# Two-layer backbone: mLSTM and attention mixers followed by routed experts

A Trainium2 kernel in Tile, and a series of changes to it. Each change is traced through the code, then its result is given.

For each of two layers, `mixers` runs an mLSTM branch and two attention branches over 512 tokens and merges them, and `moe` routes the tokens to 32 experts. Projections split fp32 operands into a float32r high and low part, and `mm3` accumulates three products in a PSUM bank. Weights stream through `wraw`, `whi` and `wlo`; large activations live in the slab tags `h`, `mg`, `qkv` and `y`; work tiles come from `t2` and `a2`, all with fixed slot counts. Modulation chunks wait in the list `mods` and are computed between projections, while expert weights are fetched ahead through the rotating list `slot_tags`. Data dependencies and slot releases order the engines, since no explicit semaphore is written in the printed code.

## The inputs

The reference program's inputs, by name, type and shape:

~~~text
x: float32 [1, 256, 1024]
c: float32 [1, 1024]
ctx: float32 [1, 256, 1024]
c_ctx: float32 [1024]
w_mod: float32 [2, 1024, 6144]
b_mod: float32 [2, 6144]
g_norm: float32 [2, 2, 1024]
w_in: float32 [2, 1024, 7440]
b_merge: float32 [2, 3, 1024]
g_qk: float32 [2, 4, 64]
rpb: float32 [2, 8, 15, 31]
b_mlstm: float32 [2, 2, 2, 4]
g_ml: float32 [2, 512]
w_branch: float32 [2, 3, 512, 1024]
w_out: float32 [2, 1024, 1024]
w_group: float32 [2, 1024, 4]
b_group: float32 [2, 4]
w_router: float32 [2, 1024, 32]
b_router: float32 [2, 32]
w_gate_up: float32 [2, 32, 1024, 512]
w_down: float32 [2, 32, 256, 1024]
~~~

## The kernel

This version passes the check below. Parts that the changes do not touch are left out, as marked.

~~~python
from contextlib import ExitStack
import numpy as np
import concourse.bass as bass
import concourse.tile as tile
from concourse import mybir
from concourse._compat import with_exitstack
from concourse.masks import make_identity
F32 = mybir.dt.float32
F32R = mybir.dt.float32r
BF16 = mybir.dt.bfloat16
I32 = mybir.dt.int32
AF = mybir.ActivationFunctionType
ALU = mybir.AluOpType
AX = mybir.AxisListType
PSUM = bass.MemoryType.PSUM
DEPTH = 2
D = 1024
LAT = 256
CTX = 256
N = LAT + CTX
KT = D // 128
EPS = 1e-6
NEG = -1e30
E_NUM = 32
DE = 256
CAP = 32
PTB = 3
A_ORDER = (0, 4, 1, 5, 2, 6, 3, 7)
class Slabs:
    def __init__(self, tiles, per):
        self.tiles, self.per = tiles, per
    def __getitem__(self, k):
        return self.tiles[k // self.per][:, k % self.per]
@with_exitstack
def tile_backbone(ctx: ExitStack, tc: tile.TileContext, T, out):
    nc = tc.nc
    const = ctx.enter_context(tc.tile_pool(name="const", bufs=1))
    slab = ctx.enter_context(tc.tile_pool(name="slab", bufs=1))
    wp = ctx.enter_context(tc.tile_pool(name="wp", bufs=1))
    tp = ctx.enter_context(tc.tile_pool(name="tp", bufs=1))
    ps = ctx.enter_context(tc.tile_pool(name="ps", bufs=1, space=PSUM))
    cnt = [0]
    def nm(p):
        cnt[0] += 1
        return f"{p}_{cnt[0]}"
    SB = {"h": 4, "mg": 2, "qkv": 6, "y": 3}
    def s8(tag, shape, dtype=F32):
        n = int(np.prod(shape))
        assert n <= 2048
        t = slab.tile([128, 2048], dtype, tag=tag, name=nm(tag), bufs=SB[tag])
        v = t[:, :n]
        if len(shape) == 2:
            v = v.rearrange("p (a b) -> p a b", b=shape[1])
        elif len(shape) == 3:
            v = v.rearrange("p (a b c) -> p a b c", b=shape[1], c=shape[2])
        return v
    def t2(shape, dtype=F32, tag="t2", bufs=4):
        return tp.tile([128] + list(shape), dtype, tag=tag, name=nm(tag), bufs=bufs)
    def bank(tag, bufs):
        return ps.tile([128, 512], F32, tag=tag, name=nm(tag), bufs=bufs)
    def pmm():
        return bank("mm", 4)
    def pat():
        return bank("at", 2)
    def ptr():
        return bank("tr", 1)
# ... lines 67 to 78 left out
    def pao():
        return bank("ao", 1)
    def a2(shape, dtype=F32):
        return t2(shape, dtype, tag="a2", bufs=4)
    stream = ["p"]
    def small(shape, dtype=F32, tag=None, bufs=1):
# ... lines 85 to 91 left out
        t = tp.tile([128, w], dtype, tag=tag, name=nm(tag), bufs=bufs)
# ... lines 93 to 99 left out
    def cst(name, shape, dtype=F32):
        t = const.tile([128] + list(shape), dtype, name="c_" + name, tag="c_" + name)
        ctile[name] = t
        return t
# ... lines 104 to 107 left out
    def load(name, shape, src, eng=None):
        t = cst(name, shape)
        (eng or nc.gpsimd).dma_start(t, src)
        return t
# ... lines 112 to 114 left out
    X = [None]
    def load_x(src, tag, nt, eng=nc.scalar):
        X[0] = slabs(tag, nt)
        n = X[0].per
        for i, t in enumerate(X[0].tiles):
            eng.dma_start(t, src[:, n * i:n * i + n, :nt])
# ... lines 121 to 158 left out
    WB = 3
    def wraw(src, shape):
        t = wp.tile([128, 2048], F32, tag="wraw", name=nm("wraw"), bufs=WB)
        v = t[:, :shape[0] * shape[1]].rearrange("p (a b) -> p a b", b=shape[1])
        nc.sync.dma_start(v, src)
        return v
    def wsplit(w, shape):
        his, los = [], []
        pieces = []
        for t in (w if isinstance(w, list) else [w]):
            n = t.shape[1]
            hk = max(m for m in (4, 2, 1) if m * shape[1] <= 1024 and n % m == 0)
            pieces += [t[:, i:i + hk] for i in range(0, n, hk)]
        for src in pieces:
            hi = wp.tile([128, 1024], F32R, tag="whi", name=nm("whi"), bufs=3)
            lo = wp.tile([128, 1024], F32R, tag="wlo", name=nm("wlo"), bufs=3)
            n = hk * shape[1]
            hv = hi[:, :n].rearrange("p (a b) -> p a b", b=shape[1])
            lv = lo[:, :n].rearrange("p (a b) -> p a b", b=shape[1])
            nc.scalar.copy(hv, src)
            nc.vector.tensor_sub(lv, src, hv.bitcast(F32))
            his.append(hv)
            los.append(lv)
        return Slabs(his, hk), Slabs(los, hk)
    modT = [cst(f"modT{l}", [48, 2]) for l in range(DEPTH)]
    def mod_chunk(l, m, acc=pmm, w=None):
        if w is None:
            w = wraw(T["wmod"][l, m], [KT, 256])
# ... lines 187 to 202 left out
    mods = [(0, m) for m in range(8, 24)] + [(1, m) for m in first] + [(1, m) for m in range(8, 24)]
    def mod_fill(n, acc=pmm, stop=0):
        for _ in range(n):
            if len(mods) > stop:
                mod_chunk(*mods.pop(0), acc)
    class Stats:
        def __init__(self, nt, split=True):
            self.nt, self.n, self.split, self.last = nt, 0, split, None
            self.acc = t2([512], tag="acc", bufs=1)
        def step(self, xk, pool=True):
# ... lines 213 to 223 left out
            self.n += 1
        def cols(self, p):
            ntt = self.nt // 128
            for i, src in enumerate((self.acc, self.last)[:1 + self.split]):
# ... lines 228 to 237 left out
        def rows(self, r, tag="a2", bufs=4):
            nt = self.nt
            p = pao()
            for t in range(nt // 128):
                nc.tensor.matmul(
                    p[:, 128 * t:128 * t + 128], lhsT=r[:, t:t + 1].to_broadcast([128, 128]), rhs=ident,
                    start=True, stop=True)
            rb = t2([512], tag=tag, bufs=bufs)
            nc.scalar.copy(rb[:, :nt], p[:, :nt])
            return rb
    def norm_scale(l, which, ks):
        part = 0 if which == 0 else 3
        n = ks.stop - ks.start
        A = small([n, 2])
        o = 8 * (part + 1)
        nc.vector.tensor_scalar(A, modT[l][:, o + ks.start:o + ks.stop], 1.0, None, op0=ALU.add)
        nc.vector.tensor_tensor(
            out=A, in0=A, in1=gnorm[:, l, which, ks].unsqueeze(2).to_broadcast([128, n, 2]), op=ALU.mult)
        return A
    def modulate(l, which, k, A, dst, xk, r, nt):
# ... lines 258 to 260 left out
        for v_ in range(nt // 256):
# ... lines 262 to 265 left out
            else:
                nc.vector.tensor_scalar(dst[:, c], xn[:, c], A[:, v_:v_ + 1], sh, op0=ALU.mult, op1=ALU.add)
    def mm3(out_, lh, ll, rh, rl, first, last):
        nc.tensor.matmul(out_, lhsT=lh, rhs=rh, start=first, stop=False)
        nc.tensor.matmul(out_, lhsT=lh, rhs=rl, start=False, stop=False)
        nc.tensor.matmul(out_, lhsT=ll, rhs=rh, start=False, stop=last)
    def s8pair(tag, nq):
        if nq == N:
            return s8(tag, [4, N], F32R), s8(tag, [4, N], F32R)
        t = s8(tag, [2, 4, nq], F32R)
        return t[:, 0], t[:, 1]
    def slabs(tag, nq, dtype=F32):
        per = 2048 // nq
        return Slabs([s8(tag, [per, nq], dtype) for _ in range(KT // per)], per)
    def split_psum(hi, lo, p):
        nc.scalar.copy(hi, p)
        nc.vector.tensor_sub(lo, p, hi.bitcast(F32))
    def prep(src):
        return wsplit(wraw(src, [KT, 256]), [KT, 256])
    def mixers(l, need_ctx, xsrc, stats):
# ... lines 286 to 288 left out
        def scaled(ks, A=None):
            A = norm_scale(l, 0, slice(ks[0], ks[-1] + 1)) if A is None else A
            for k in ks:
                for v_ in range(2):
                    c, a = slice(256 * v_, 256 * v_ + 256), A[:, k - ks[0], v_:v_ + 1]
                    nc.scalar.activation(h0[k][:, c], x[k][:, c], AF.Copy, scale=a)
                    nc.vector.scalar_tensor_tensor(
                        l0[k][:, c], x[k][:, c], a, h0[k][:, c].bitcast(F32), op0=ALU.mult, op1=ALU.subtract)
        def shifted(ks, A=None):
            A = norm_scale(l, 0, slice(ks[0], ks[-1] + 1)) if A is None else A
            for k in ks:
                hk = t2([512])
                modulate(l, 0, k, A[:, k - ks[0]], hk, x[k], r, N)
                nc.scalar.copy(hh[k], hk)
                nc.vector.tensor_sub(hl[k], hk, hh[k].bitcast(F32))
        spad = small([48], tag="spad", bufs=1)
        def shift_parts(ks):
            nc.vector.tensor_copy(
                spad[:, 2 * ks.start:2 * ks.stop].rearrange("p (k v) -> p k v", v=2), modT[l][:, ks.start:ks.stop])
            if ks.stop == KT:
                for c in (16, 32):
                    nc.vector.tensor_copy(spad[:, c:c + 16], spad[:, 0:16])
# ... lines 311 to 326 left out
        def full_norm():
            return (Slabs([s8("h", [4, N], F32R) for _ in range(2)], 4) for _ in range(2))
        if l == 0:
            def mod_w(m, tag):
                w = s8(tag, [KT, 256]) if tag else wraw(T["wmod"][0, m], [KT, 256])
                if tag:
                    nc.sync.dma_start(w, T["wmod"][0, m])
                return w
            def split(w, hi, lo):
                for i in range(0, KT, 2):
                    h, o = (t.tiles[i // t.per][:, i % t.per:i % t.per + 2] for t in (hi, lo))
                    nc.scalar.copy(h, w[:, i:i + 2])
                    nc.vector.tensor_sub(o, w[:, i:i + 2], h.bitcast(F32))
                return hi, lo
            X[0] = x = slabs("mg", N)
            def load_x2(i):
                nc.sync.dma_start(x.tiles[i // 2][:, 2 * (i % 2):2 * (i % 2) + 2], T["xT"][:, 2 * i:2 * i + 2])
            wm = {4: mod_w(4, "h")}
            w0 = wraw(win[12], [KT, 256])
            load_x2(0)
            wm[5] = mod_w(5, "h")
            load_x2(1)
            w1 = wraw(win[13], [KT, 256])
            load_x2(2)
            wm[6] = mod_w(6, "h")
            load_x2(3)
            wm[7] = mod_w(7, "h")
            h0 = Slabs([s8("qkv", [4, N], F32R) for _ in range(2)], 4)
            l0 = Slabs([s8("qkv", [4, N], F32R) for _ in range(2)], 4)
            stats = Stats(N, False)
            mod_chunk(0, 4, pat, wm[4])
            pre_w = [split(w0, Slabs([s8("qkv", [KT, 256], F32R)], KT), Slabs([
                tp.tile([128, 4, 256], F32R, tag="PT", name=nm("wl"), bufs=PTB) for _ in range(2)], 4))]
            for j in range(4):
# ... lines 361 to 363 left out
                if j == 1:
                    pre_w.append(split(w1, Slabs([s8("y", [KT, 256], F32R)], KT),
                                       Slabs([s8("y", [KT, 256], F32R)], KT)))
                for k in (2 * j, 2 * j + 1):
                    stats.step(x[k], False)
            r = stats.rows(stats.cols(pao()), "acc", 1)
            hh, hl = full_norm()
            for j in range(4):
                mod_chunk(0, j, pat, mod_w(j, None))
                shift_parts(slice(2 * j, 2 * j + 2))
                shifted((2 * j, 2 * j + 1))
            for c in range(len(pre_w)):
                shift_share(c, pre_w[c])
        else:
            x = X[0]
            h0 = Slabs([s8("qkv", [4, N], F32R) for _ in range(2)], 4)
            l0 = Slabs([s8("qkv", [4, N], F32R) for _ in range(2)], 4)
            shift_parts(slice(0, KT))
            w, A = lead.pop()
            pre_w = [w]
            scaled(range(KT), A)
            r = stats.rows(stats.cols(pao()), "acc", 1)
            shift_share(0, pre_w[0])
            hh, hl = full_norm()
            shifted(range(KT), A)
        rope = t2([2, 2, 32])
# ... lines 390 to 392 left out
        ropet = tp.tile([128, 2, 2, 4, 32], F32, tag="ropet", name=nm("ropet"), bufs=1)
        for a in range(2):
            for j in range(4):
                g = gqkb[:, a, 32 * (j // 2):32 * (j // 2) + 32]
                nc.gpsimd.tensor_tensor(
                    out=ropet[:, :, a, j, :], in0=rope[:, :, j % 2, :],
                    in1=g.unsqueeze(1).to_broadcast([128, 2, 32]), op=ALU.mult)
        def proj_t(src, ntt, wid=256):
            if wid == 256:
                wh, wl = prep(src)
            else:
                wh, wl = wsplit([wraw(src[:, 4 * i:4 * i + 4], [4, wid]) for i in range(2)], [KT, wid])
            if wid == 256:
                banks = [pmm() for _ in range(ntt // 2)]
                views = [banks[t // 2][:, 256 * (t % 2):256 * (t % 2) + 256] for t in range(ntt)]
            else:
                banks = [pmm() for _ in range(ntt)]
                views = [b[:, :wid] for b in banks]
            for k in range(KT):
                for t in range(ntt):
                    c = slice(128 * t, 128 * t + 128)
                    mm3(views[t], hh[k][:, c], hl[k][:, c], wh[k], wl[k], k == 0 and (wid != 256 or t % 2 == 0), k == KT - 1 and (wid != 256 or t % 2 == 1))
            mod_fill(1, stop=16 + 2 if l == 0 else 0)
            flush()
            return banks, views
        def proj_f(src, nt, use, hh=hh, hl=hl):
            wh, wl = src if isinstance(src, tuple) else prep(src)
            pp = [pmm() for _ in range(2)]
            for k in range(KT):
                for i in range(2):
                    c = slice(128 * i, 128 * i + 128)
                    mm3(pp[i][:, :nt], wh[k][:, c], wl[k][:, c], hh[k][:, :nt], hl[k][:, :nt], k == 0, k == KT - 1)
            for i in range(2):
                use(i, pp[i][:, :nt])
            mod_fill(1, stop=16 + 2 if l == 0 else 0)
        def qknorm(pv, H, is_q):
            sq = t2([512])
            sqv = sq[:, :2 * H * 64].rearrange("p (t h d) -> p t h d", t=2, d=64)
            nc.scalar.activation(sqv, pv, AF.Square)
            st = small([2 * H])
            nc.vector.tensor_reduce(
                st.rearrange("p (t h) -> p t h", t=2), sqv, axis=AX.X, op=ALU.add)
            v = small([2 * H])
            if is_q:
                nc.vector.tensor_scalar(v, st, 64.0 * EPS, None, op0=ALU.add)
            else:
                nc.vector.tensor_scalar(v, st, 1.0 / 64, EPS, op0=ALU.mult, op1=ALU.add)
# ... lines 440 to 451 left out
            def tb(j):
                return ropet[:, :, a, j, :].unsqueeze(2).to_broadcast([128, 2, H, 32])
# ... lines 454 to 461 left out
        def to_T(parts, H, dst, gain, lat_gain):
            for p in range(H // 2):
                q = pmm()
                for t in range(2 * len(parts)):
                    src = parts[t // 2][:, t % 2, 2 * p:2 * p + 2, :].rearrange("p h d -> p (h d)")
# ... lines 467 to 470 left out
                else:
                    nc.scalar.copy(dst(p)[:, :256], q[:, :256])
                    if n > 256:
                        nc.scalar.activation(dst(p)[:, 256:], q[:, 256:n], AF.Copy, scale=gain)
        def qk_chunk(banks, H, cols, a, is_q, dst, rope_lat):
            parts = []
            for b, bk in enumerate(banks):
                pv = bk.rearrange("p (t c) -> p t c", t=2)[:, :, cols].rearrange("p t (h d) -> p t h d", d=64)
                x = qknorm(pv, H, is_q)
                if b == 0 and rope_lat:
                    x = do_rope(x, H, a)
                parts.append(x)
            later.append(lambda: to_T(parts, H, dst, gqkT[:, l, a:a + 1], not rope_lat))
        later = []
        def flush():
            while later:
                later.pop(0)()
        def attention(qT, kTv, vof, bias, yh, yl):
            def part(p, o, lat):
                k0, nkt = (0, 4) if lat else (2, 2)
                q0, nk = 128 * k0, 128 * nkt
                for qt in range(2):
                    PT = tp.tile([128, 2, 4, 128], F32, tag="PT", name=nm("PT"), bufs=PTB)
                    q = slice(q0 + 128 * qt, q0 + 128 * qt + 128)
                    S = [pat()[:, :nk] for _ in range(2)]
                    for hf in range(2):
                        rows = slice(64 * hf, 64 * hf + 64)
                        nc.tensor.matmul(S[hf], lhsT=qT[rows, p, q], rhs=kTv(p)[rows, q0:N], start=True, stop=True)
                    if lat and bias is not None:
# ... lines 500 to 505 left out
                    if lat:
                        P = [a2([512]) for _ in range(2)]
                    else:
                        P = a2([512])
                        P = [P[:, 0:256], P[:, 256:512]]
# ... lines 511 to 535 left out
        def gate(br, f, dst, p):
            nc.scalar.activation(dst, p, AF.Tanh, bias=hbm[:, l, br, f:f + 1], scale=0.5)
        def gates(br):
            G = slabs("qkv", nq)
            for c in range(4):
                proj_f(win[16 + 4 * br + c], nq, lambda i, p: gate(br, 2 * c + i, G[2 * c + i], p))
            return G
        def merge(br, yh, yl, G=None):
            for c in range(4):
                wb = wsplit(wraw(T["wbr"][l, br, c], [4, 256]), [4, 256])
                def branch(i, g):
                    f = 2 * c + i
                    bp = pmm()
                    cc = slice(128 * i, 128 * i + 128)
                    for k in range(4):
                        mm3(bp[:, :nq], wb[0][k][:, cc], wb[1][k][:, cc], yh[:, k, :nq], yl[:, k, :nq], k == 0, k == 3)
                    if br == 2:
                        if f == 0:
                            merged.append(slabs("mg", nq))
                        nc.vector.scalar_tensor_tensor(
                            merged[0][f][:, :nq], g[:, :nq], 1.0, bp[:, :nq], op0=ALU.add, op1=ALU.mult)
                    else:
                        nc.vector.scalar_tensor_tensor(
                            g[:, :nq], g[:, :nq], 1.0, bp[:, :nq], op0=ALU.add, op1=ALU.mult)
                        nc.gpsimd.tensor_tensor(
                            out=merged[0][f][:, :nq], in0=merged[0][f][:, :nq], in1=g[:, :nq], op=ALU.add)
                def use(i, p):
                    g = t2([512])
                    gate(br, 2 * c + i, g[:, :nq], p)
                    branch(i, g)
                if G is None:
                    proj_f(win[16 + 4 * br + c], nq, use)
                else:
                    for i in range(2):
                        branch(i, G[2 * c + i])
        kTM = s8("qkv", [4, N])
        qTM = s8("qkv", [4, N])
        shares = []
        def use_k(f, p, early):
            if not early:
                nc.scalar.activation(kTM[:, f], p, AF.Copy, scale=128 ** -0.5)
                return
            nc.vector.scalar_tensor_tensor(kTM[:, f], p, 128 ** -0.5, r, op0=ALU.mult, op1=ALU.mult)
            shares.append(f)
        for c in range(2):
            if c < len(pre_w):
                proj_f(pre_w[c], N, lambda i, p: use_k(2 * c + i, p, True), h0, l0)
            else:
                proj_f(win[12 + c], N, lambda i, p: use_k(2 * c + i, p, False))
        for c in range(2):
            proj_f(win[10 + c], nq, lambda i, p: nc.scalar.copy(qTM[:, 2 * c + i, :nq], p))
        for f in shares:
            for v_ in range(2):
                c = slice(256 * v_, 256 * v_ + 256)
                nc.vector.tensor_scalar(kTM[:, f, c], kTM[:, f, c], shb[:, f, v_:v_ + 1], None, op0=ALU.add)
        vM = s8("qkv", [4, 512])
        banks, views = proj_t(T["winp"][l], 4, 272)
        pre = small([4, 16], tag="pre", bufs=1)
        for t in range(4):
            nc.vector.tensor_copy(vM[:, t, 0:256], views[t][:, 0:256])
            nc.vector.tensor_tensor(out=pre[:, t], in0=views[t][:, 256:272], in1=bml[:, l], op=ALU.add)
        banks, views = proj_t(win[9], 4)
        for b in range(2):
            nc.vector.tensor_copy(vM[:, 2 * b:2 * b + 2, 256:512], banks[b].rearrange("p (t c) -> p t c", t=2))
        stream[0] = "a"
        prv = pre.rearrange("p t (d g h) -> p t d g h", d=2, g=2)
# ... lines 602 to 611 left out
        parts = tp.tile([128, 4, 2, 3, 4], BF16, tag="lfp", name=nm("lfp"), bufs=1)
# ... lines 613 to 635 left out
        G = small([4, 8], tag="G", bufs=1)
        Gv = G.rearrange("p t (d h) -> p t d h", d=2)
        nc.vector.tensor_sub(Gv, prv[:, :, :, 0, :], Bcv)
        yt = s8("mg", [4, N])
        nG = [None] * 4
        mc = [None] * 4
        ssq = [None] * 4
        def gate_rows(h):
            nG[h] = tp.tile([128, 2, 512], F32, tag="PT", name=nm("nG"), bufs=PTB)
# ... lines 645 to 655 left out
        def scan_tiles(h, lat):
# ... lines 657 to 659 left out
            W = s8(("y", "y", "mg")[unit[0] % 3], [2, 2, 512])
# ... lines 661 to 678 left out
            for j in range(2):
                t = tb + j
                S = pat() if lat else Sb[:, 256 * j:256 * j + 256]
# ... lines 682 to 694 left out
            for j in range(2):
                P = W[:, j, 0, :nk]
                nc.vector.tensor_scalar(P, P, rd[:, j, 0:1], None, op0=ALU.mult)
                nc.vector.scalar_tensor_tensor(P, W[:, j, 1, :nk], rd[:, j, 1:2], P, op0=ALU.mult, op1=ALU.add)
                PT = a2([512])
# ... lines 700 to 712 left out
        def head_rms(h):
            vv = small([4], tag="vv", bufs=2)
            nc.vector.tensor_scalar(vv[:, :ntq], ssq[h][:, :ntq], 1.0 / 128, EPS, op0=ALU.mult, op1=ALU.add)
            hr[h] = small([4], tag="hr", bufs=2)
            nc.gpsimd.tensor_tensor(out=hr[h][:, :ntq], in0=vv[:, :ntq], in1=powm[:, :ntq], op=ALU.pow)
        def head_norm(h):
            yv = yt[:, h, :nq].rearrange("p (t f) -> p t f", f=128)
            nc.vector.tensor_tensor(
                out=yv, in0=yv, in1=hr[h][:, :ntq].unsqueeze(2).to_broadcast([128, ntq, 128]), op=ALU.mult)
            transposed(
                yv, yt[:, h, :nq], lambda dst, q: nc.scalar.activation(dst, q, AF.Copy, scale=hgml[:, l, h:h + 1]))
# ... lines 724 to 737 left out
        vA = t2([4, 128], tag="kva", bufs=2)
        banks, views = proj_t(win[0], 4)
        for b in range(2):
            nc.vector.tensor_copy(
                vA[:, 2 * b:2 * b + 2], banks[b].rearrange("p (t c) -> p t c", t=2)[:, :, 128:256])
        qk_chunk(banks, 2, slice(0, 128), 1, False, lambda p: kTA, True)
        qTA = s8("qkv", [4, N])
        for c in range(2):
            banks, views = proj_t(win[1 + c], ntq)
            qk_chunk(banks, 4, slice(0, 256), 0, True, lambda p, c=c: qTA[:, 2 * c + p], True)
        kTB = s8("qkv", [4, N])
        for c in range(2):
            banks, views = proj_t(win[3 + c], 4)
            qk_chunk(banks, 4, slice(0, 256), 3, False, lambda p, c=c: kTB[:, 2 * c + p], False)
        vB = s8("qkv", [4, 512])
        for c in range(2):
            banks, views = proj_t(win[5 + c], 4)
            for b in range(2):
                nc.vector.tensor_copy(
                    vB[:, 2 * b:2 * b + 2, 256 * c:256 * c + 256], banks[b].rearrange("p (t c) -> p t c", t=2))
        qTB = s8("qkv", [4, N])
        for c in range(2):
            banks, views = proj_t(win[7 + c], ntq)
            qk_chunk(banks, 4, slice(0, 256), 2, True, lambda p, c=c: qTB[:, 2 * c + p], False)
        flush()
        yhA, ylA = s8pair("qkv", nq)
        stream[0] = "a"
        attention(
# ... lines 766 to 768 left out
        def use_o(h, p):
            o = t2([512])
            nc.scalar.activation(o[:, :nq], p, AF.Tanh, bias=0.0, scale=0.5)
            nc.vector.scalar_tensor_tensor(
                o[:, :nq], o[:, :nq], 1.0, yt[:, h, :nq], op0=ALU.add, op1=ALU.mult)
            split_psum(yhM[:, h, :nq], ylM[:, h, :nq], o[:, :nq])
# ... lines 775 to 780 left out
        def bias(p, qt):
            b = biases[bi[0] % len(biases)]
            bi[0] += 1
            nc.sync.dma_start(b, T["rpb"][l, p, qt])
            nc.gpsimd.tensor_tensor(out=b, in0=b, in1=cmask.unsqueeze(1).to_broadcast([128, 8, 64]), op=ALU.add)
            return b.rearrange("p (h j) c -> p h (j c)", h=2)
# ... lines 787 to 793 left out
        if not need_ctx:
            for c, tag in enumerate(['y', 'qkv']):
                w0.append(s8(tag, [KT, 256]))
                nc.sync.dma_start(w0[-1], T["wout"][l, c])
        merge(1, yh, yl, gates(1))
        load_x(xsrc, "qkv", nq)
        xT = X[0]
        mh = slabs("h", nq, F32R)
# ... lines 802 to 805 left out
                ml[k][:, :nq], merged[0][k][:, :nq], 0.5, mh[k][:, :nq].bitcast(F32), op0=ALU.mult, op1=ALU.subtract)
        rt = Router(l, nq)
        st = Stats(nq)
        for c in range(4):
            wh, wl = wsplit(w0[c], [KT, 256]) if c < len(w0) else prep(T["wout"][l, c])
            for i in range(2):
                f = 2 * c + i
                p = pmm()
                cc = slice(128 * i, 128 * i + 128)
                for k in range(KT):
                    mm3(p[:, :nq], wh[k][:, cc], wl[k][:, cc], mh[k][:, :nq], ml[k][:, :nq], k == 0, k == KT - 1)
                for v_ in range(nq // 256):
                    s = slice(256 * v_, 256 * v_ + 256)
                    nc.vector.scalar_tensor_tensor(
                        xT[f][:, s], p[:, s], modT[l][:, 16 + f, v_:v_ + 1], xT[f][:, s], op0=ALU.mult, op1=ALU.add)
                st.step(xT[f])
                rt.step(xT[f], f)
        start_fetch(l, nq)
        return st, rt
    fetched, slot_tags, lead = {}, [], []
    NQ = E_NUM // 4
    def start_fetch(l, nt):
        fetched.clear()
        if nt == N:
            slot_tags[:] = ["qkv"] * 4 + ["wraw"] * 3
            fetch_up(l, 0, range(4))
        else:
            slot_tags[:] = ["qkv"] * 4 + ["mg", "y"] + ["qkv"] + ["h"] * 2 + ["wraw"] * 2 + ["mg", "wraw"] + ["whi", "wlo"] * 3
            fetch_up(l, 0)
            fetch_up(l, 1)
            fetch_down(l, 0)
    def fetch_slot(src):
        def slot(k):
            tag = slot_tags.pop(0)
            if tag not in ("mg", "y"):
                slot_tags.append(tag)
            if tag not in ("wraw", "whi", "wlo"):
                return s8(tag, [k, 512])
            t = wp.tile([128, k * 512], F32R if tag != "wraw" else F32, tag=tag, name=nm(tag), bufs=WB)
            return (t.bitcast(F32) if tag != "wraw" else t).rearrange("p (a b) -> p a b", b=512)
        h = 2 if slot_tags[0] in ("whi", "wlo") else 1
        w = Slabs([slot(4 // h) for _ in range(h)], 4 // h)
        for i, t in enumerate(w.tiles):
            nc.sync.dma_start(t, src[:, w.per * i:w.per * i + w.per])
        return w
    def fetch_up(l, q, ks=range(KT)):
        if q < NQ:
            fetched.setdefault(("up", q), []).extend(fetch_slot(T["wgu"][l, q, k]) for k in ks)
    def fetch_down(l, q):
        if q < NQ:
            fetched["down", q] = [[fetch_slot(T["wdn"][l, q, cc, kk]) for kk in range(2)] for cc in range(2)]
    class Router:
        def __init__(self, l, nt):
            self.l, self.nt, self.ps = l, nt, pat()
            mt = tp.tile([128, 4, 256], F32, tag="PT", name=nm("mt"), bufs=PTB).rearrange("p a b -> p (a b)")
# ... lines 861 to 864 left out
            self.lg = mt[:, 0:144].rearrange("p (t e) -> p t e", e=36)
            self.A = norm_scale(l, 1, slice(0, KT))
            self.c = mt[:, 864:936].rearrange("p (v e) -> p v e", e=36)
            self.wA = []
            cp = pat()
            for v_ in range(nt // 256):
                wa = mt[:, 288 * (v_ + 1):288 * (v_ + 2)].rearrange("p (k e) -> p k e", e=36)
                nc.vector.tensor_tensor(
                    out=wa, in0=w, in1=self.A[:, :, v_:v_ + 1].to_broadcast([128, KT, 36]), op=ALU.mult)
                self.wA.append(wa)
                for k in range(KT):
                    nc.tensor.matmul(
# ... lines 877 to 879 left out
        def step(self, xk, k):
            ntt = self.nt // 128
            for t in range(ntt):
                nc.tensor.matmul(
                    self.ps[:, 36 * t:36 * t + 36], lhsT=xk[:, 128 * t:128 * t + 128], rhs=self.wA[t // 2][:, k],
                    start=(k == 0 and t == 0), stop=(k == KT - 1 and t == ntt - 1))
        def finish(self, st):
            ntt = self.nt // 128
            r = self.r = st.cols(self.ps[:, 256:256 + 2 * ntt])
            lg = self.lg[:, :ntt]
            nc.vector.tensor_tensor(
                out=lg, in0=self.ps[:, :36 * ntt].rearrange("p (t e) -> p t e", e=36),
                in1=r.unsqueeze(2).to_broadcast([128, ntt, 36]), op=ALU.mult)
            for v_ in range(self.nt // 256):
                c = slice(2 * v_, 2 * v_ + 2)
                nc.vector.tensor_tensor(
                    out=lg[:, c], in0=lg[:, c], in1=self.c[:, v_:v_ + 1].to_broadcast([128, 2, 36]), op=ALU.add)
# ... lines 897 to 908 left out
    def moe(l, nt, st, rt):
# ... lines 910 to 913 left out
        if l == 0:
            mod_fill(5)
            fetch_up(l, 0, range(4, KT))
            fetch_up(l, 1)
# ... lines 918 to 939 left out
        sel = tp.tile([128, 4, 32], BF16, tag="sel", name=nm("sel"), bufs=1)
# ... lines 941 to 950 left out
        mt = tp.tile([128, 4, 256], F32, tag="PT", name=nm("mt"), bufs=PTB).rearrange("p a b -> p (a b)")
# ... lines 952 to 974 left out
        whi = tp.tile([128, 4, 32], F32R, tag="hn", name=nm("dwh"), bufs=1)
# ... lines 976 to 982 left out
        rwT = tp.tile([128, 512], F32R, tag="ropet", name=nm("rwT"), bufs=1)
# ... lines 984 to 988 left out
        mi = tp.tile([1, 8], I32, tag="mi", name=nm("mi"), bufs=1)
# ... lines 990 to 1030 left out
        def emit(f):
            nc.sync.dma_start(out[:, f:f + 2], xT.tiles[0][:, f:f + 2])
        def one_hots(o):
            if nt == N:
                t_ = wp.tile([128, 1024], F32R, tag="whi", name=nm("whi"), bufs=3)
            else:
                t_ = tp.tile([128, 1024], F32R, tag="PT", name=nm("S"), bufs=PTB)
            S = t_[:, :256 * ntt].rearrange("p (t e s) -> p t e s", t=ntt, e=8)
            for j in range(ntt):
                nc.vector.tensor_tensor(
                    out=S[:, j], in0=rw[:, j, 64 + 8 * o:72 + 8 * o].unsqueeze(2).to_broadcast([128, 8, CAP]),
                    in1=iotas.unsqueeze(1).to_broadcast([128, 8, CAP]), op=ALU.is_equal)
            return t_[:, :256 * ntt].rearrange("p (v t n) -> p v t n", t=2, n=256)
        def gather(S, v_, xe, k2):
            p = pmm()
            for k in (2 * k2, 2 * k2 + 1):
                for t in range(2):
                    for part, ht in enumerate((hth, htl)):
                        nc.tensor.matmul(
                            p[:, 256 * (k % 2):256 * (k % 2) + 256],
                            lhsT=ht[v_][:, t, 128 * k:128 * k + 128], rhs=S[:, v_, t],
                            start=(t == 0 and part == 0), stop=(t == 1 and part == 1))
            nc.scalar.copy(xe[:, 2 * k2:2 * k2 + 2], p.rearrange("p (k n) -> p k n", k=2))
        whs = tp.tile([128, 16], F32, tag="whs", name=nm("whs"), bufs=1)
        def scatter_mats(q):
# ... lines 1056 to 1058 left out
            if nt == N:
                C = wp.tile([128, 1024], F32R, tag="wlo", name=nm("wlo"), bufs=3)
            else:
                C = t2([512], F32R)
# ... lines 1063 to 1074 left out
        def gate_up(q, xe, gps, ks=range(KT)):
            for k in ks:
                w = fetched["up", q][k]
                for v_ in range(ns):
                    for e in range(4):
                        s0 = 128 * (q % 2) + CAP * e
                        nc.tensor.matmul(
                            gps[v_][CAP * e:CAP * e + CAP], lhsT=xe[v_][:, k, s0:s0 + CAP], rhs=w[e],
                            start=(k == 0), stop=(k == KT - 1))
        def swiglu(q, v_, gp):
            th = a2([512])
            nc.scalar.activation(th[:, 0:256], gp[:, 0:256], AF.Tanh, bias=0.0, scale=0.5)
            nc.vector.scalar_tensor_tensor(
                th[:, 0:256], th[:, 0:256], 1.0, gp[:, 0:256], op0=ALU.add, op1=ALU.mult)
            nc.vector.scalar_tensor_tensor(
                th[:, 256:512], th[:, 0:256], whs[:, 2 * q + v_:2 * q + v_ + 1], gp[:, 256:512],
                op0=ALU.mult, op1=ALU.mult)
            ths[q, v_] = th
        def act_T(q):
            p = ptr()
            for v_ in range(ns):
                for i in range(2):
                    c = 256 * v_ + 128 * i
                    nc.tensor.transpose(p[:, c:c + 128], ths[q, v_][:, 256 + 128 * i:384 + 128 * i], ident)
            aT = t2([ns, 2, 128], tag="kva", bufs=2)
            nc.scalar.copy(aT, p[:, 0:nt].rearrange("p (v a b) -> p v a b", v=ns, a=2))
            return aT
# ... lines 1102 to 1115 left out
        S = one_hots(0)
# ... lines 1117 to 1124 left out
        for q in range(NQ):
            o = q // 2
            if q % 2 == 0 and o < 3:
                S = one_hots(o + 1)
# ... lines 1129 to 1151 left out
        if l == 0:
            lead.append((prep(T["win"][1, 12]), norm_scale(1, 0, slice(0, KT))))
            for _ in range(5):
                w = s8("qkv", [KT, 256])
                nc.sync.dma_start(w, T["wmod"][mods[0]])
                mod_chunk(*mods.pop(0), pat, w)
        top = nc.values_load(mi[0:1, 0:1], min_val=0, max_val=2048,
                             skip_runtime_bounds_check_because="the key is 1024 + a rank below 512, or a rank")
        with tc.If(top >= 1024 + CAP):
# ... lines 1161 to 1164 left out
            nc.vector.tensor_copy(ec, iota32)
            hT = Slabs([s8("mg", [4, N]) for _ in range(2)], 4)
            for t in range(ntt):
                for k in range(KT):
                    q = ptr()
                    c = slice(128 * k, 128 * k + 128)
                    nc.tensor.matmul(q[:, :128], lhsT=hth[t // 2][:, t % 2, c].bitcast(F32), rhs=ident, start=True, stop=False)
                    nc.tensor.matmul(q[:, :128], lhsT=htl[t // 2][:, t % 2, c].bitcast(F32), rhs=ident, start=False, stop=True)
                    nc.vector.tensor_copy(hT[k][:, 128 * t:128 * t + 128], q[:, :128])
            with tc.For_i(0, NQ, 1) as q4:
                for e in range(4):
                    g0, g1 = (wraw(
                        T["wgu"][l, bass.ds(q4, 1), 4 * hf:4 * hf + 4, :, e].rearrange("o k p n -> p (o k) n"), [4, 512])
                        for hf in range(2))
                    w0 = wraw(T["wdn"][l, bass.ds(q4, 1), :, :, :, e].rearrange("o c k p n -> p (o c k) n"), [4, 512])
                    wq = small([32])
                    nc.vector.tensor_scalar(wq, ec, 0.0, 0.5, op0=ALU.is_equal, op1=ALU.mult)
# ... lines 1182 to 1204 left out
                    for f in range(KT):
                        p = pmm()
                        for kk in range(2):
                            nc.tensor.matmul(
                                p[:, :nt], lhsT=w0[:, 2 * (f // 4) + kk, 128 * (f % 4):128 * (f % 4) + 128], rhs=aT[:, kk, :nt],
                                start=(kk == 0), stop=(kk == 1))
                        for v_ in range(nt // 256):
                            c = slice(256 * v_, 256 * v_ + 256)
                            nc.vector.scalar_tensor_tensor(
                                xT[f][:, c], p[:, c], modT[l][:, 40 + f, v_:v_ + 1], xT[f][:, c], op0=ALU.mult, op1=ALU.add)
# ... lines 1215 to 1224 left out
    sp = ctx.enter_context(tc.tile_pool(name="spill", bufs=1, space=bass.MemoryType.DRAM))
    xs = sp.tile([128, KT, N], F32, name="xs")
# ... lines 1227 to 1230 left out
def _pack(inputs):
    a = {k: np.asarray(v) for k, v in inputs.items()}
    P = 128
    def kmaj(w):
        return np.ascontiguousarray(w.reshape(w.shape[0] // P, P, w.shape[1]).transpose(1, 0, 2))
    T = {}
    tok = np.concatenate([a["x"][0], a["ctx"][0]], axis=0)
    T["xT"] = kmaj(tok.T)
    T["cT"] = kmaj(np.stack([a["c"][0], a["c_ctx"]], axis=1))
    T["bmod"] = np.ascontiguousarray(a["b_mod"].reshape(DEPTH, 48, P).transpose(2, 0, 1))
    T["gnorm"] = np.ascontiguousarray(a["g_norm"].reshape(DEPTH, 2, KT, P).transpose(3, 0, 1, 2))
    T["bmerge"] = np.ascontiguousarray(a["b_merge"].reshape(DEPTH, 3, KT, P).transpose(3, 0, 1, 2))
    T["gml"] = np.ascontiguousarray(a["g_ml"].reshape(DEPTH, 4, P).transpose(2, 0, 1))
    T["gqkT"] = np.ascontiguousarray(np.concatenate([a["g_qk"], a["g_qk"]], axis=2).transpose(2, 0, 1))
    T["gqkb"] = np.ascontiguousarray(a["g_qk"][:, 0:2])
    T["bml"] = np.ascontiguousarray(a["b_mlstm"].reshape(DEPTH, 16))
    c = np.arange(64)
    dc = np.clip(c[None] - c[:, None] + 15, 0, 30)
    rpb = a["rpb"][:, :, :, dc].transpose(0, 1, 3, 2, 4)
    rpb = np.stack([np.concatenate([rpb[:, :, :, 7 - r:11 - r] for r in (2 * qt, 2 * qt + 1)], axis=2)
                    for qt in range(2)], axis=2)
    T["rpb"] = np.ascontiguousarray(
        rpb.reshape(DEPTH, 4, 2, 2, P, 4, 64).transpose(0, 1, 3, 4, 2, 5, 6).reshape(DEPTH, 4, 2, P, 8, 64))
    T["wmod"] = np.ascontiguousarray(
        a["w_mod"].reshape(DEPTH, KT, P, 24, 256).transpose(0, 3, 2, 1, 4))
    w = a["w_in"]
    aq = np.concatenate([np.arange(64 * h, 64 * h + 64) for h in A_ORDER])
    cols = np.concatenate([
        np.arange(512, 768), aq, np.arange(1280, 2304), np.arange(768, 1280),
        np.arange(3328 + 256, 3840), np.arange(2304, 3328), np.arange(3840, 4352), np.arange(4368, 7440)])
    assert len(cols) == 28 * 256
    T["win"] = np.ascontiguousarray(
        w[:, :, cols].reshape(DEPTH, KT, P, 28, 256).transpose(0, 3, 2, 1, 4))
    pc = np.concatenate([np.arange(3328, 3328 + 256), np.arange(4352, 4368)])
    T["winp"] = np.ascontiguousarray(w[:, :, pc].reshape(DEPTH, KT, P, 272).transpose(0, 2, 1, 3))
    wb = a["w_branch"].copy()
    wb[:, 0] = a["w_branch"][:, 0][:, aq]
    T["wbr"] = np.ascontiguousarray(wb.reshape(DEPTH, 3, 4, P, 4, 256).transpose(0, 1, 4, 3, 2, 5))
    T["wout"] = np.ascontiguousarray(a["w_out"].reshape(DEPTH, KT, P, 4, 256).transpose(0, 3, 2, 1, 4))
    T["wr"] = np.ascontiguousarray(
        np.concatenate([a["w_group"], a["w_router"]], axis=2).reshape(DEPTH, KT, P, 36).transpose(0, 2, 1, 3))
    T["br"] = np.ascontiguousarray(np.concatenate([a["b_group"], a["b_router"]], axis=1))
    T["wgu"] = np.ascontiguousarray(
        a["w_gate_up"].reshape(DEPTH, 8, 4, KT, P, 512).transpose(0, 1, 3, 4, 2, 5))
    T["wdn"] = np.ascontiguousarray(
        a["w_down"].reshape(DEPTH, 8, 4, 2, P, 2, 512).transpose(0, 1, 5, 3, 4, 2, 6))
    T.update(_constants())
    return T
def _constants():
    C = {}
    t = np.arange(LAT)
    row, col = (t // 64).astype(np.float32), (t % 64).astype(np.float32)
    inv = np.float32(10000.0) ** (-np.arange(16, dtype=np.float32) / np.float32(16))
    ang = np.concatenate([row[:, None] * inv, col[:, None] * inv], axis=-1).astype(np.float32)
    cs = np.stack([np.cos(ang), np.sin(ang)], axis=1).astype(np.float32)
    C["rope"] = np.ascontiguousarray(cs.reshape(2, 128, 2, 32).transpose(1, 0, 2, 3))
    c = np.arange(64)
    st = np.clip(c - 8, 0, 48)
# ... lines 1289 to 1293 left out
    for qt in range(2):
        q = np.arange(128) + 128 * qt
        mm[qt, 0] = np.where(s[None] <= q[:, None], 0.0, -NEG)
        mm[qt, 1] = np.where(s[None] >= q[:, None], 0.0, -NEG)
    C["mmask"] = np.ascontiguousarray(mm.transpose(2, 0, 1, 3)).astype(mybir.dt.np(BF16))
    p = np.arange(128)
    C["tri"] = np.ascontiguousarray(np.stack(
        [(p[:, None] <= p[None]), (p[:, None] >= p[None]), (p[:, None] % 32 == p[None]), (p[:, None] < p[None])],
        axis=1).astype(np.float32))
    C["iotas"] = np.tile(np.arange(CAP, dtype=np.float32) + 1024, (128, 1))
    C["iota32"] = np.tile(np.arange(32, dtype=np.float32), (128, 1))
    C["iota8"] = np.tile(np.arange(8, dtype=np.float32), (128, 1))
    C["iotap"] = (np.arange(128) % CAP + 1024).astype(np.float32).reshape(128, 1)
    return C
def kernel(**inputs):
# ... lines 1309 to 1312 left out
    T = {
        n: nc.dram_tensor("in_" + n, v.shape, mybir.dt.from_np(v.dtype), kind="ExternalInput").ap()
        for n, v in arrays.items()
    }
    out = nc.dram_tensor("out_x", (128, KT, LAT), F32, kind="ExternalOutput").ap()
# ... lines 1318 to 1320 left out
    y = np.asarray(r.results[0]["out_x"])
    return np.ascontiguousarray(y.transpose(2, 1, 0).reshape(1, LAT, D))
~~~

## The check

Each version is built for the chip and then run in the instruction-level simulator with its race detector on. The run must end, and the outputs must be finite and agree with the reference within bounds. A version can fail by a data race (a PSUM bank conflict among them), a semaphore race, a deadlock, NaN or inf, wrong values, a read of memory that it has not written, or a refusal by the build. The simulator fills memory that was never written with NaN and refuses most reads of bytes that still belong to an earlier tile. Tile gives a tile its slot at its first write; tiles of one tag take their slots in the order in which the code first writes them, while other ready work may be reordered; a deadlock over slots is found when the kernel is built.

## Change 1, to the kernel above

~~~diff
--- before.py
+++ after.py
@@ -825,7 +825,6 @@
     fetched, slot_tags, lead = {}, [], []
     NQ = E_NUM // 4
     def start_fetch(l, nt):
-        fetched.clear()
         if nt == N:
             slot_tags[:] = ["qkv"] * 4 + ["wraw"] * 3
             fetch_up(l, 0, range(4))
~~~

The change removes `fetched.clear()` from `start_fetch`, so that the dictionary `fetched` is carried over from layer 0 to layer 1. Two things are to be checked: whether `fetched["up", q][k]` in layer 1's `gate_up` names a tile that layer 1 fetched, and whether each `fetched["down", q]` is replaced by layer 1's `fetch_down` before it is read.

Layer 0 leaves eight tiles under each `("up", q)`. In layer 1, `setdefault(("up", q), []).extend(...)` finds that list and appends at indices 8 to 15, while `gate_up` reads `fetched["up", q][k]` for `k` from 0 to 7. Layer 1's matmuls thus name layer 0's tiles, and a tile's slot comes back only after all its accesses.

For 512 tokens `slot_tags` rotates four `qkv` and three `wraw`. `X` holds two of the six `qkv` slots; the fetches `k` = 0 to 3 take the other four, and `k` = 4 to 6 take all three of `wraw`. The fetch for `k` = 7 wants `qkv` again, so an earlier weight tile must be released. That release awaits layer 1's `gate_up`, which needs layer 0's finished tokens, which need layer 0's `gate_up(0)` with `k` = 7. The circle is closed.

`fetched["down", q] = ...` is an assignment, so any old value would be replaced there. Reading layer 0's `up` weights would also give wrong values, but the deadlock is met first, at the build.

Verdict: it deadlocks.

Result: the version deadlocked.

~~~text
DeadlockException: Deadlock detected!
Tile qkv_1072_6087 (needed by I-6088, InstDMACopy from kernel.py::848) is waiting for a slot of tag 'qkv' of pool 'slab' (bufs=6); all of that tag's slots are held by qkv_1002_5610, qkv_1003_5611, qkv_1048_5972, qkv_1049_5974, qkv_1050_5976, qkv_1051_5978.
Tile wraw_1076_6095 (needed by I-6096, InstDMACopy from kernel.py::848) is waiting for a slot of tag 'wraw' of pool 'wp' (bufs=3); all of that tag's slots are held by wraw_1069_6081, wraw_1070_6083, wraw_1071_6085.
Tile ao_1260_7018 (needed by I-7019, InstMatmult from kernel.py::1067) is waiting for a slot of tag 'ao' of pool 'ps' (bufs=1); all of that tag's slots are held by ao_1259_7015.
[cut]
~~~

## Change 2, to the kernel above

~~~diff
--- before.py
+++ after.py
@@ -413,8 +413,19 @@
                     c = slice(128 * t, 128 * t + 128)
                     mm3(views[t], hh[k][:, c], hl[k][:, c], wh[k], wl[k], k == 0 and (wid != 256 or t % 2 == 0), k == KT - 1 and (wid != 256 or t % 2 == 1))
             mod_fill(1, stop=16 + 2 if l == 0 else 0)
-            flush()
             return banks, views
+        def proj_w(i, ntt):
+            banks = [pmm() for _ in range(ntt)]
+            for half in range(2):
+                wh, wl = wsplit(wraw(T["winw"][l, i, half], [4, 512]), [4, 512])
+                for kp in range(2):
+                    for t in range(ntt):
+                        c = slice(128 * t, 128 * t + 128)
+                        for j in (2 * kp, 2 * kp + 1):
+                            k = 4 * half + j
+                            mm3(banks[t], hh[k][:, c], hl[k][:, c], wh[j], wl[j], k == 0, k == KT - 1)
+            mod_fill(2, stop=16 + 2 if l == 0 else 0)
+            return banks
         def proj_f(src, nt, use, hh=hh, hl=hl):
             wh, wl = src if isinstance(src, tuple) else prep(src)
             pp = [pmm() for _ in range(2)]
@@ -1261,6 +1272,8 @@
     assert len(cols) == 28 * 256
     T["win"] = np.ascontiguousarray(
         w[:, :, cols].reshape(DEPTH, KT, P, 28, 256).transpose(0, 3, 2, 1, 4))
+    T["winw"] = np.ascontiguousarray(
+        w[:, :, cols[256:256 * 9]].reshape(DEPTH, 2, 4, P, 4, 512).transpose(0, 4, 1, 3, 2, 5))
     pc = np.concatenate([np.arange(3328, 3328 + 256), np.arange(4352, 4368)])
     T["winp"] = np.ascontiguousarray(w[:, :, pc].reshape(DEPTH, KT, P, 272).transpose(0, 2, 1, 3))
     wb = a["w_branch"].copy()
~~~

The change removes `flush()` from `proj_t`, defines a function `proj_w` that the shown code does not call, and packs a new input `T["winw"]` for it. Two things are to be checked: whether the `parts` tiles queued in `later` can all keep their slots until the `flush()` ahead of `yhA`, and whether `T["winw"]` has a valid shape and is accepted as an input that nothing reads.

Each `qk_chunk` leaves in `later` a lambda that holds `parts`, one tile per bank. `win[0]`, `win[3]` and `win[4]` give two banks each and the four query chunks at least one, so ten or more parts await the one `flush()` ahead of `yhA`. A part is up to 2 × 4 × 64 = 512 floats in the layout of `sqv`. Tag `t2`, from which `qknorm` takes `sq`, has four slots, and no printed tag has more than six.

A part is freed by its `to_T`, which first needs `q = pmm()`. Tag `mm` is first written in code order, so that bank stands behind every `proj_t` bank through `win[8]`. Those banks share four slots, a chunk's bank is returned only after `qknorm` has read it, and `qknorm` needs, for its own part, a slot of the tag that waiting parts hold. Parts wait for `to_T`, and `to_T` waits behind parts: a deadlock.

`T["winw"]` takes 2048 columns; 1024 × 2048 equals 2 × 4 × 128 × 4 × 512, so the reshape is valid. It becomes an `ExternalInput` that no executed line reads.

Verdict: it deadlocks.

Result: the version deadlocked.

~~~text
DeadlockException: Deadlock detected!
Tile ropet_740_4246 (needed by I-4257, InstDMACopy from kernel.py::795) is waiting for a slot of tag 'ropet' of pool 'tp' (bufs=1); all of that tag's slots are held by ropet_90_512.
Tile t2_350_2000 (needed by I-2003, InstTensorTensor from kernel.py::468) is waiting for a slot of tag 't2' of pool 'tp' (bufs=4); all of that tag's slots are held by t2_326_1845, t2_332_1861, t2_348_1997, t2_349_1999.
Tile mm_384_2181 (needed by I-2183, InstMatmult from kernel.py::269) is waiting for a slot of tag 'mm' of pool 'ps' (bufs=4); all of that tag's slots are held by mm_340_1875, mm_361_2027, mm_362_2028, mm_364_2127.
[cut]
~~~

## Change 3, to the kernel above

~~~diff
--- before.py
+++ after.py
@@ -413,8 +413,18 @@
                     c = slice(128 * t, 128 * t + 128)
                     mm3(views[t], hh[k][:, c], hl[k][:, c], wh[k], wl[k], k == 0 and (wid != 256 or t % 2 == 0), k == KT - 1 and (wid != 256 or t % 2 == 1))
             mod_fill(1, stop=16 + 2 if l == 0 else 0)
-            flush()
             return banks, views
+        def proj_w(i, ntt):
+            banks = [pmm() for _ in range(ntt)]
+            for half in range(2):
+                wh, wl = wsplit(wraw(T["winw"][l, i, half], [4, 512]), [4, 512])
+                for kp in range(2):
+                    for t in range(ntt):
+                        c = slice(128 * t, 128 * t + 128)
+                        for j in (2 * kp, 2 * kp + 1):
+                            k = 4 * half + j
+                            mm3(banks[t], hh[k][:, c], hl[k][:, c], wh[j], wl[j], k == 0, k == KT - 1)
+            return banks
         def proj_f(src, nt, use, hh=hh, hl=hl):
             wh, wl = src if isinstance(src, tuple) else prep(src)
             pp = [pmm() for _ in range(2)]
~~~

The change removes `flush()` from `proj_t` and defines a function `proj_w` that reads `T["winw"]`. Two things are to be checked: whether `proj_w` stays uncalled, given that the shown `_pack` makes no `T["winw"]`, and whether the tiles in `parts` that each `qk_chunk` leaves to `later` can all stay live until the explicit `flush()` without a later tile of their tags needing a slot.

The name `proj_w` is printed only in its own `def`. Defining it runs none of its body, so the lookup `T["winw"]` is never made, no bank or `wraw` tile is taken for it, and the missing key does no harm.

In the kernel above, `proj_t` ended with `flush()`, so a chunk's `to_T` came right after the next projection. Now nothing between `qk_chunk(banks, 2, ...)` on `win[0]` and the `flush()` after `win[8]` empties `later`. Seven chunks queue there: three with two parts and four with at least one, ten parts or more. Each has up to 512 floats, while `t2`, which supplies `sq`, has four slots and the largest printed tag has six.

Running `to_T` early cannot help. Its `q = pmm()` is first written after every `proj_t` bank through `win[8]` in tag `mm`, which has four slots. A chunk's bank returns only after `qknorm` has read it; `qknorm`, for its own part, waits for a slot of the tag that the waiting parts fill; that tag waits for parts to be freed; parts wait for `to_T`. The circle closes and the build stops in a deadlock.

Verdict: it deadlocks.

Result: the version deadlocked.

~~~text
DeadlockException: Deadlock detected!
Tile ropet_740_4246 (needed by I-4257, InstDMACopy from kernel.py::794) is waiting for a slot of tag 'ropet' of pool 'tp' (bufs=1); all of that tag's slots are held by ropet_90_512.
Tile t2_350_2000 (needed by I-2003, InstTensorTensor from kernel.py::467) is waiting for a slot of tag 't2' of pool 'tp' (bufs=4); all of that tag's slots are held by t2_326_1845, t2_332_1861, t2_348_1997, t2_349_1999.
Tile mm_384_2181 (needed by I-2183, InstMatmult from kernel.py::269) is waiting for a slot of tag 'mm' of pool 'ps' (bufs=4); all of that tag's slots are held by mm_340_1875, mm_361_2027, mm_362_2028, mm_364_2127.
[cut]
~~~
